# A change to a kernel

A Trainium2 kernel in Tile. Each change is traced through the code before it is run; then its result is given, and at the end why.

## The inputs

From the reference program:

~~~python
D_MODEL = 1024
BATCH = 1
SEQ = 2048
DEPTH = 1
GRID_W = 64
HEAD_DIM = 64
NA_HEADS = D_MODEL // 256
NA_WIDTH = NA_HEADS * HEAD_DIM
NA_KR_MAX = 8
NA_KC = 16
MLA_HEADS = D_MODEL // 128
MLA_NOPE = 64
MLA_ROPE = 32
MLA_V = 64
MLA_Q_RANK = 384
MLA_KV_RANK = 256
MLA_WIDTH = MLA_HEADS * MLA_V
ROPE_THETA = 10000.0
Q_BLOCK = 128
CONV_WIDTH = D_MODEL // 4
CONV_K = 3
D_MIX = NA_WIDTH + MLA_WIDTH + CONV_WIDTH
D_IN = 3 * NA_WIDTH + MLA_Q_RANK + MLA_KV_RANK + MLA_ROPE + 3 * CONV_WIDTH
OUT_GROUPS = D_MIX // HEAD_DIM
D_FF = -(-8 * D_MODEL // (3 * 256)) * 256
EPS = 1e-6
kernel_name = 'hybrid_na_mla_shortconv_encoder'
_drawn_inputs = setup_inputs
def setup_inputs(seed: int = 0) -> dict:
    key = jax.random.key(seed)
    ks = jax.random.split(key, 24)
    f32 = jnp.float32
    def dense(k, shape, fan_in, mult=1.0):
        return jax.random.normal(k, shape, f32) * (mult * fan_in ** -0.5)
    def gain(k, shape):
        return 1.0 + 0.05 * jax.random.normal(k, shape, f32)
    def small(k, shape, s):
        return s * jax.random.normal(k, shape, f32)
    L = DEPTH
    return {
        'x': jax.random.normal(ks[0], (BATCH, SEQ, D_MODEL), f32),
        'c': jax.random.normal(ks[1], (BATCH, D_MODEL), f32),
        'positions': jnp.broadcast_to(jnp.arange(SEQ, dtype=jnp.int32), (BATCH, SEQ)),
        'norm1_g': gain(ks[2], (L, D_MODEL)),
        'norm2_g': gain(ks[3], (L, D_MODEL)),
        'w_ada': dense(ks[4], (L, D_MODEL, 6 * D_MODEL), D_MODEL, 0.5),
        'b_ada': small(ks[5], (L, 6 * D_MODEL), 0.02),
        'w_in': dense(ks[6], (L, D_MODEL, D_IN), D_MODEL),
        'na_q_g': gain(ks[7], (L, HEAD_DIM)),
        'na_k_g': gain(ks[8], (L, HEAD_DIM)),
        'na_rpb': small(ks[9], (L, NA_HEADS, 2 * NA_KR_MAX - 1, 2 * NA_KC - 1), 0.05),
        'mla_q_a_g': gain(ks[10], (L, MLA_Q_RANK)),
        'mla_kv_a_g': gain(ks[11], (L, MLA_KV_RANK)),
        'mla_w_uq': dense(ks[12], (L, MLA_Q_RANK, MLA_HEADS * (MLA_NOPE + MLA_ROPE)), MLA_Q_RANK),
        'mla_w_ukv': dense(ks[13], (L, MLA_KV_RANK, MLA_HEADS * (MLA_NOPE + MLA_V)), MLA_KV_RANK),
        'mla_qn_g': gain(ks[14], (L, MLA_NOPE)),
        'mla_kn_g': gain(ks[15], (L, MLA_NOPE)),
        'mla_qr_g': gain(ks[16], (L, MLA_ROPE)),
        'mla_kr_g': gain(ks[17], (L, MLA_ROPE)),
        'conv_w': dense(ks[18], (L, CONV_K, CONV_WIDTH), CONV_K),
        'conv_b': small(ks[19], (L, CONV_WIDTH), 0.02),
        'out_norm_g': gain(ks[20], (L, D_MIX)),
        'w_out': dense(ks[21], (L, D_MIX, D_MODEL), D_MIX),
        'w_gu': dense(ks[22], (L, D_MODEL, 2 * D_FF), D_MODEL),
        'w_down': dense(ks[23], (L, D_FF, D_MODEL), D_FF),
    }
def setup_inputs(seed=0):
    import zlib
    import numpy as np
    out = dict(_drawn_inputs(seed))
    spreads = {}
    factors = {'norm1_g': 3.715,
     'norm2_g': 4.034,
     'na_q_g': 8.0,
     'na_k_g': 8.0,
     'na_rpb': 8.0,
     'mla_q_a_g': 8.0,
     'mla_kv_a_g': 5.076,
     'mla_qn_g': 8.0,
     'mla_kn_g': 8.0,
     'mla_qr_g': 8.0,
     'mla_kr_g': 8.0,
     'conv_b': 64.0,
     'out_norm_g': 4.079}
    for name, (base, spread) in spreads.items():
        noise = np.random.default_rng([zlib.crc32(name.encode()), seed]).standard_normal(out[name].shape)
        drawn = base * np.exp(spread * noise) if base else spread * noise
        out[name] = __import__('jax').numpy.asarray(drawn.astype(out[name].dtype))
    for name, factor in factors.items():
        out[name] = (out[name] * factor).astype(out[name].dtype)
    return out
~~~

## The kernel

This version passes the check below. Parts that the changes do not touch are left out, as marked.

~~~python
import math
from collections import deque
from contextlib import ExitStack
from functools import partial
import numpy as np
import concourse.bass as bass
import concourse.tile as tile
from concourse import mybir
from concourse.masks import make_identity
from concourse._compat import with_exitstack
F32 = mybir.dt.float32
F32R = mybir.dt.float32r
# ... lines 13 to 20 left out
P = 128
T = 2048
D = 1024
KD = D // P
CH = 512
NCH = T // CH
NTT = CH // P
# ... lines 28 to 30 left out
NOPE = 64
ROPE = 32
# ... lines 33 to 68 left out
def encoder_trunk(ctx: ExitStack, tc: tile.TileContext, x, cols, pos, inv, rg, ind, sel, b_ada, w_ada, w_adat, crow, w_in, w_conv3,
# ... lines 70 to 72 left out
    dma = nc.sync.dma_start
    const = ctx.enter_context(tc.tile_pool(name="const", bufs=1))
# ... lines 75 to 88 left out
    ident = const.tile([P, P], F32, name="ident")
# ... lines 90 to 100 left out
    a2 = const.tile([P, KD], F32, name="a2")
    b2 = const.tile([P, KD], F32, name="b2")
    g1b = const.tile([P, D], F32, name="g1b")
    g2b = const.tile([P, D], F32, name="g2b")
# ... lines 105 to 108 left out
    def rstd(dst, ssq, n, inv_n):
        g.tensor_scalar(dst, ssq, inv_n, EPS, ALU.mult, ALU.add)
        g.tensor_tensor(out=dst, in0=dst, in1=mh[:, 0:1].broadcast_to([P, n]), op=ALU.pow)
    with ExitStack() as c1:
        mk = lambda name, bufs, **kw: c1.enter_context(tc.tile_pool(name=name, bufs=bufs, reuse_waits="tile", **kw))
# ... lines 114 to 119 left out
        small = mk("small", 4)
# ... lines 121 to 125 left out
        ev = mk("ev", 2)
# ... lines 127 to 131 left out
            return banks["tp"].tile([P, CH], F32, name="tp")
# ... lines 133 to 156 left out
        def ada_rows(dst, c0, j):
            js = slice(j * CH, (j + 1) * CH)
            st = {}
            def load(k0):
                if k0 == 0:
                    dma(dst[:, js], b_ada[:, c0 + j * CH:c0 + (j + 1) * CH].broadcast_to([P, CH]))
                    st["acc"] = adacc.tile([P, CH], F32, name="acc")
                acc = st["acc"]
                wt = ada.tile([P, 2, CH], F32, name="wt")
                dma(wt, w_ada[k0 * P:(k0 + 2) * P, c0 + j * CH:c0 + (j + 1) * CH].rearrange("(k p) n -> p k n", p=P))
                for k in range(2):
                    ck = cact[:, k0 + k:k0 + k + 1]
                    if k0 + k == 0:
                        v.tensor_scalar(acc, wt[:, k], ck, None, ALU.mult)
                    else:
                        v.scalar_tensor_tensor(acc, wt[:, k], ck, acc, ALU.mult, ALU.add)
# ... lines 173 to 220 left out
        def split_w(raw, kk, n, eng=v):
# ... lines 222 to 238 left out
        def split_upto(n, eng=v):
# ... lines 240 to 249 left out
        side, slow, rare, ticks = deque(), deque(), deque(), [0]
# ... lines 251 to 261 left out
        def tok_major(ps, hT, nk, n, k, hi, lo):
            first, last = k == 0, k == nk - 1
# ... lines 264 to 278 left out
        def proj(hT, nk, n, before=None):
# ... lines 280 to 293 left out
        def split_scaled(tp, hi, lo, gcol, w=P):
# ... lines 295 to 298 left out
        def load_x(c, t, xt):
            xx = xp.tile([P, D], F32, name="xx")
# ... lines 301 to 315 left out
        def modulate(tp, hT, f, eng, scalar=False):
# ... lines 317 to 326 left out
        def p_cq(c, ps, then=None):
            cq = tm.tile([P, NTT, QR], F32, name="cq")
            ss = small.tile([P, NTT], F32, name="ssq")
# ... lines 330 to 335 left out
            rs = small.tile([P, NTT], F32, name="rsq")
# ... lines 337 to 340 left out
        def t_cq(c, cq, cqT):
            def flip(k):
                tp = transposes(lambda t: cq[:, t, k * P:(k + 1) * P], P)
                th = latq.tile([P, CH], F32R, name="cqh")
                tl = latq.tile([P, CH], F32R, name="cql")
                split_scaled(tp, th, tl, colt[:, C_QA + k:C_QA + k + 1])
                cqT.append((th, tl))
            side.extend(partial(flip, k) for k in range(QR // P))
        NKV = KVR + ROPE
        def p_ckv(c, hT):
            ps = proj(hT, KD, NKV)
            ckv = tm.tile([P, NTT, NKV], F32, name="ckv")
            ss = small.tile([P, 2 * NTT], F32, name="ssk")
            for t in range(NTT):
# ... lines 355 to 357 left out
                s.activation(junk[:, KVR:NKV], ckv[:, t, KVR:], AF.Square,
                             accum_out=ss[:, NTT + t:NTT + t + 1])
            rs = small.tile([P, 2 * NTT], F32, name="rsk")
# ... lines 361 to 374 left out
        def t_ckv(c, a, ckvT):
            ckv, kr = a
            csl = slice(c * CH, (c + 1) * CH)
            def flip(k):
                tp = transposes(lambda t: ckv[:, t, k * P:(k + 1) * P], P)
                th = lat.tile([P, CH], F32R, name="ckh")
                tl = lat.tile([P, CH], F32R, name="ckl")
                split_scaled(tp, th, tl, colt[:, C_KVA + k:C_KVA + k + 1])
                ckvT.append((th, tl))
# ... lines 384 to 392 left out
        def heads_norm(ps):
            qk = tm.tile([P, NTT, CH], F32, name="qk")
            ss = small.tile([P, NTT, 8], F32, name="ssn")
# ... lines 396 to 400 left out
            rs = small.tile([P, NTT, 8], F32, name="rsn")
# ... lines 402 to 409 left out
        def t_nqk(c, qk):
            csl = slice(c * CH, (c + 1) * CH)
            def flip(j):
                tp = transposes(lambda t: qk[:, t, j * P:(j + 1) * P], P)
                eh = ev.tile([P, CH], F32R, name="eh")
                el = ev.tile([P, CH], F32R, name="el")
                if j < 2:
                    tv = tp.rearrange("p (r a b) -> p a r b", a=4, b=16)
                    ehv = eh.rearrange("p (a r b) -> p a r b", a=4, b=16)
                    s.activation(ehv, tv, AF.Copy, scale=gnq)
                    tg = junkp.tile([P, CH], F32, name="hf", bufs=2)
                    v.tensor_scalar(tg.rearrange("p (a r b) -> p a r b", a=4, b=16), tv, gnq, None, ALU.mult)
                    g.tensor_tensor(out=el, in0=tg, in1=eh.bitcast(F32), op=ALU.subtract)
                else:
                    split_scaled(tp, eh, el, colt[:, C_NK:C_NK + 1])
                psl = slice((j % 2) * P, (j % 2 + 1) * P)
                dma((nqh if j < 2 else nkhd)[psl, csl], eh.bitcast(F32))
                dma((nql if j < 2 else nkld)[psl, csl], el.bitcast(F32))
# ... lines 428 to 438 left out
        def feat_major(ps, hT, k, hi, lo):
            first, last = k == 0, k == KD - 1
# ... lines 441 to 458 left out
        def conv(c, j, ps, gc=None):
            tok0 = c * CH
            ut = cv.tile([P, CH + 4], F32, name="ut")
            gb = cv.tile([P, CH + 2], F32, name="gb")
# ... lines 463 to 488 left out
        def p_uq(c, cqT, grp):
            ps = proj(cqT, QR // P, QR)
            ss = small.tile([P, 2, NTT * 4], F32, name="ssu")
# ... lines 492 to 504 left out
            rs = small.tile([P, 2, NTT * 4], F32, name="rsu")
# ... lines 506 to 521 left out
        def t_uq(c, a, grp):
            qn, qrr = a
            csl = slice(c * CH, (c + 1) * CH)
            def flip(j):
                tp = transposes(lambda t: qn[:, t, 2 * j:2 * j + 2].rearrange("p h d -> p (h d)"), P)
                eh = ev.tile([P, CH], F32R, name="eh")
                el = ev.tile([P, CH], F32R, name="el")
                split_scaled(tp, eh, el, colt[:, C_QN:C_QN + 1])
                psl = slice((grp * 2 + j) * P, (grp * 2 + j + 1) * P)
                dma(qnh[psl, csl], eh.bitcast(F32))
                dma(qnl[psl, csl], el.bitcast(F32))
# ... lines 533 to 544 left out
        def t_kn(c, kn):
            csl = slice(c * CH, (c + 1) * CH)
            def flip(j):
                tp = transposes(lambda t: kn[:, t, j * P:(j + 1) * P], P)
                eh = ev.tile([P, CH], F32R, name="eh")
                el = ev.tile([P, CH], F32R, name="el")
                split_scaled(tp, eh, el, colt[:, C_KN:C_KN + 1])
                psl = slice(j * P, (j + 1) * P)
                dma(knh[psl, csl], eh.bitcast(F32))
                dma(knl[psl, csl], el.bitcast(F32))
# ... lines 555 to 584 left out
        cb = adacc.tile([P, D], F32, name="cb")
        hT = []
        with ExitStack() as c0:
            for name, n in (("tp", 1), ("mm", 7)):
                banks[name] = c0.enter_context(tc.tile_pool(name=name + "0", bufs=n, reuse_waits="tile", space=PSUM))
            with tc.manual_schedule(engines={ET.PE, ET.Activation, ET.DVE, ET.Pool, ET.SP}):
                dma(cb, crow.broadcast_to([P, D]))
# ... lines 592 to 602 left out
                ada_cols(0, 0, wts.pop(0)[1], 1, a1, b1, C_N1)
# ... lines 604 to 606 left out
                for f in range(KD):
# ... lines 608 to 616 left out
                    if f + 1 < KD:
                        for e, wt in enumerate(wts.pop(f + 1)):
# ... lines 619 to 632 left out
        banks.update(tp=mk("ptp", 2, space=PSUM), mm=mk("pmm", 6, space=PSUM))
        rest = [lambda f=f, e=e: ada_cols(1, f, ada_load(1, f, e), e, a2, b2, C_N2)
                for f in range(KD) for e in range(2)]
        for d, c0 in ((g1b, 2 * D), (g2b, 5 * D)):
# ... lines 637 to 645 left out
        with tc.manual_schedule(engines={ET.PE, ET.SP}):
            for c in range(NCH):
                lastc = c == NCH - 1
# ... lines 649 to 655 left out
                if not lastc:
                    xn, hn = [], []
                    slow.extendleft([lambda xn=xn: scale_x(xn, stats_x(xn))]
                                    + [partial(load_x, c + 1, t, xn) for t in reversed(range(NTT))])
# ... lines 660 to 674 left out
                if c == 0:
                    rare.extend(rest)
# ... lines 677 to 681 left out
                if not lastc:
                    later(5 - len(side))
                    side.extend([partial(flip_h, xn, hn, KD)] * 5)
# ... lines 685 to 689 left out
            while rare:
                rare.popleft()()
    SC = QKD ** -0.5
    c4 = ctx.enter_context(ExitStack())
    mk4 = lambda name, bufs, **kw: c4.enter_context(tc.tile_pool(name=name, bufs=bufs, reuse_waits="tile", **kw))
    with ExitStack() as c3:
        mk3 = lambda name, bufs, **kw: c3.enter_context(tc.tile_pool(name=name, bufs=bufs, reuse_waits="tile", **kw))
# ... lines 697 to 699 left out
        def load_head(h):
# ... lines 701 to 706 left out
            ns, rs = slice(h * NOPE, (h + 1) * NOPE), slice(h * ROPE, (h + 1) * ROPE)
            dma(qh[:NOPE].bitcast(F32), qnh[ns])
            dma(qh[NOPE:QKD].bitcast(F32), qrh[rs])
# ... lines 710 to 712 left out
            dma(ql[NOPE:].bitcast(F32), qrl[rs])
# ... lines 714 to 722 left out
            ps = pmx.tile([P, 2, CH], F32, name="ps")
# ... lines 724 to 729 left out
        mla = [(h, qc) for h in range(MH) for qc in range(NCH)]
        mxs = {}
        with ExitStack() as c2:
            mk = lambda name, bufs, **kw: c2.enter_context(tc.tile_pool(name=name, bufs=bufs, reuse_waits="tile", **kw))
# ... lines 734 to 743 left out
            bias, nqs, vts, ots = {}, {}, {}, {}
# ... lines 745 to 751 left out
            def load_unit(r, cg):
                r0, nr = RWIN[r]
                c0, wc = CWIN[cg]
                nq = nqp.tile([P, NAH, P], F32R, name="nq")
                for e in range(2):
                    dma(nq[e * HD:(e + 1) * HD].bitcast(F32), heads_of((nqh, nql)[e], r * CH + cg * P, P))
                nqs[(r, cg)] = nq
# ... lines 759 to 763 left out
                vts[(r, cg)] = vt
                load_bias((RCAT[r], CCAT[cg]))
            def load_bias(key):
                if key not in bias:
# ... lines 768 to 770 left out
                    bias[key] = bt
            def scores(r, cg, h):
                r0, nr = RWIN[r]
                c0, wc = CWIN[cg]
                nkeys = nr * wc
                sp = pss.tile([P, CH], F32, name="sp")
                qs = nqs[(r, cg)][:, h]
# ... lines 778 to 780 left out
                sb = nw.tile([P, 480], F32, name="sb", bufs=5)
                mx = nsm.tile([P, 1], F32, name="mx")
                v.tensor_tensor_reduce(sb[:, :nkeys], sp[:, :nkeys], bias[(RCAT[r], CCAT[cg])][:, h], -1.0, 3.0e38, ALU.add, ALU.min, mx)
                pr = sb
                sm = nsm.tile([P, 1], F32, name="sm")
                s.activation(pr[:, :nkeys], sb[:, :nkeys], AF.Exp, scale=-1.0, bias=mx, accum_out=sm)
# ... lines 787 to 790 left out
            def kts(r, cg):
                nr, wc = RWIN[r][1], CWIN[cg][1]
                return [(i * wc, min(4, nr - i) * wc) for i in range(0, nr, 4)]
            def flip(r, cg, h, pr):
                kt = kts(r, cg)
                tp = pst.tile([P, CH], F32, name="tp")
                for j, (o, n) in enumerate(kt):
                    pe.transpose(out=tp[:n, j * P:(j + 1) * P], in_=pr[:, o:o + n], identity=ident)
                pt = nw.tile([P, 4, P], F32, name="pt", bufs=4)
                n0 = kt[0][1]
                nf = sum(1 for _, n in kt if n == n0)
                s.activation(pt[:n0, :nf], tp[:n0, :nf * P].rearrange("p (j q) -> p j q", q=P), AF.Copy)
                if nf < len(kt):
                    n = kt[-1][1]
                    s.activation(pt[:n, nf], tp[:n, nf * P:(nf + 1) * P], AF.Copy)
                return pt
            def values(r, cg, hp, pair):
                kt = kts(r, cg)
                op = pso.tile([P, CH], F32, name="op")
                for j, (o, n) in enumerate(kt):
                    for e, pt in enumerate(pair):
                        h = 2 * hp + e
                        pe.matmul(op[e * HD:(e + 1) * HD, :P], vts[(r, cg)][:n, j, h * HD:(h + 1) * HD], pt[:n, j],
                                  start=j == 0, stop=j == len(kt) - 1, skip_group_check=True)
                if cg == 0:
                    ots[hp] = nop.tile([P, CH], F32, name=f"ot{hp}")
                s.activation(ots[hp].rearrange("p (r q) -> p r q", q=GW)[:, :, cg * 16:(cg + 1) * 16],
                             op[:, :P].rearrange("p (r q) -> p r q", q=16), AF.Copy)
                if cg == 3:
                    dma(mixT[hp * P:(hp + 1) * P, r * CH:(r + 1) * CH], ots[hp])
            units = [(r, cg, h) for r in range(4) for cg in range(4) for h in range(NAH)]
            prs, pts = {}, {}
            S1, S2 = 3, 5
            M0 = len(units) - 22
            NKA = (len(raws) - 18, len(raws) - 4)
            with tc.manual_schedule(engines={ET.SP}):
                with tc.high_priority():
                    for c in range(NCH):
# ... lines 829 to 838 left out
                for i in range(len(units) + S2):
# ... lines 840 to 844 left out
                    if i < len(units):
                        r, cg, h = units[i]
                        with tc.issue_after(last_store[0].ins):
                            if h == 1 and 12 <= i + 4 < len(units):
                                load_unit(*units[i + 4][:2])
                            if (r, h) == (0, 0) and 1 <= cg < 3:
                                load_keys(1, cg + 1)
                            if (r, cg, h) == (2, 0, 0):
                                load_head(0)
                        prs[i] = scores(*units[i])
                    if 0 <= i - S1 < len(units):
                        pts[i - S1] = flip(*units[i - S1], prs.pop(i - S1))
                    w = i - S2
                    if 0 <= w < len(units) and w % 2:
                        r, cg, h = units[w]
                        values(r, cg, h // 2, (pts.pop(w - 1), pts.pop(w)))
                hds.append(mk3("hdb", 1, side="right"))
# ... lines 862 to 864 left out
        small = mk4("small3", 4)
        t2 = mk4("t2", 6)
        dwr = mk4("dwr", 4)
        c5 = ctx.enter_context(ExitStack())
        sqp = c5.enter_context(tc.tile_pool(name="sqp", bufs=1, reuse_waits="tile"))
        egp = c5.enter_context(tc.tile_pool(name="egp", bufs=2, reuse_waits="tile"))
        acp = c5.enter_context(tc.tile_pool(name="acp", bufs=2, reuse_waits="tile"))
# ... lines 872 to 877 left out
        def tmp(dt=F32):
            return t2.tile([P, CH], dt, name="t2")
# ... lines 880 to 884 left out
        for hf in range(2):
            it = tmp()
# ... lines 887 to 893 left out
        def wd_combos():
# ... lines 895 to 897 left out
            def load(k):
                for e, t in enumerate(blocks(k)):
                    r0 = (e // 2) * hr + k * P
                    dma(t, w_down[r0:r0 + P, (e % 2) * CH:(e % 2 + 1) * CH])
            load(0)
            for k in range(NFF // 2):
                if k + 1 < NFF // 2:
                    load(k + 1)
                b11, b12, b21, b22 = blocks(k)
                for i, (o, x0, x1) in enumerate(((b11, b12, b11), (b12, b22, b12), (b22, b22, b11), (b21, b21, b22))):
                    yield
                    g.tensor_tensor(out=o, in0=x0, in1=x1, op=ALU.subtract)
                    r0 = (0, 2, 1, 3)[i] * hr + k * P
                    dma(wdt[r0:r0 + P, :], o)
        def mix_in(c, pool, bank, res, adders, per, bper):
# ... lines 913 to 918 left out
            def load(f0):
                f1 = f0 + 2
                dma(mh_[:, f0:f1].bitcast(F32), halves(mixT[f0 * P:f1 * P, csl]))
            load(0)
            load(6)
            st = bank()
            raws, sqs = {}, []
            order = (0, 1, 6, 7, 2, 3, 4, 5)
            def stats():
                for e in range(4):
                    f, sq = sqs.pop(0)
                    pe.matmul(st[e * 32:e * 32 + 16], indf[:, f * 16:(f + 1) * 16], sq, start=f in order[:4],
                              stop=f in order[4:], skip_group_check=True)
            for i, f in enumerate(order):
                raw = mh_[:, f].bitcast(F32)
                raws[f] = raw
                sq = tmp()
                if c > 1:
                    g.tensor_tensor(out=sq, in0=raw, in1=raw, op=ALU.mult)
                else:
                    s.activation(sq, raw, AF.Square)
                sqs.append((f, sq))
                if i in (1, 3):
                    load(order[i + 3])
                if i % per == per - 1:
                    yield
                if i == 5:
                    stats()
            yield
            stats()
            yield
            v2 = tmp()
# ... lines 951 to 953 left out
            r2 = tmp()
            s.activation(r2[:16], e2, AF.Exp, scale=-0.5)
            yield
            w2 = tmp()
# ... lines 958 to 961 left out
            v.tensor_tensor(out=rhl[32:], in0=e2, in1=rhl[:16].bitcast(F32), op=ALU.subtract)
            yield
            yield
            for f in range(KD):
                if f % bper == 0:
                    yield
                ps = bank()
                pe.matmul(ps, selr[:, f * P:(f + 1) * P], rhl, start=True, stop=True)
                vv = tmp()
                v.scalar_tensor_tensor(vv, raws[f], colt[:, C_ON + f:C_ON + f + 1], ps, ALU.mult, ALU.mult)
                s.activation(mh_[:, f], vv, AF.Copy)
                adders[f % 2].tensor_tensor(out=ml_[:, f], in0=vv, in1=mh_[:, f].bitcast(F32), op=ALU.subtract)
            res.extend((mh_[:, f], ml_[:, f]) for f in range(KD))
        NP = T // P // 2
        def gather_max(u):
            m4 = mxp.tile([P, NTT], F32, name="m4")
            v.reduce_max(m4, mxs.pop(u), axis=AX.X)
            return m4
        def put_max(u, m4):
# ... lines 981 to 983 left out
            pe.transpose(out=tp[:NTT, :P], in_=m4, identity=ident)
# ... lines 985 to 993 left out
        def finish(u, tl):
            h, qc = u
            qsl = slice(qc * CH, (qc + 1) * CH)
            o = mo.tile([P, CH], F32, name="o", bufs=2)
# ... lines 998 to 1005 left out
        def sums(u, tl, stage):
# ... lines 1007 to 1015 left out
            elif stage == 2:
                tl["al"] = mo.tile([P, CH], F32R, name="al")
                g.tensor_tensor(out=tl["al"], in0=acc[:, 0], in1=tl["ah"].bitcast(F32), op=ALU.subtract)
# ... lines 1019 to 1022 left out
            else:
                s2 = ms.tile([1, CH], F32, name="s2")
                s.activation(s2, tl["sp"][:1], AF.Square, scale=math.sqrt(EPS))
                dma(s2d[h:h + 1, qc * CH:(qc + 1) * CH], s2)
# ... lines 1027 to 1037 left out
        def weights(u, kp, st, tl):
            p = pw.tile([P, 2, CH], F32, name="p32")
            s.activation(p, st, AF.Exp, scale=SC)
# ... lines 1041 to 1053 left out
        with tc.manual_schedule(engines={ET.PE, ET.Activation, ET.DVE, ET.Pool}):
            for n in range(0, nslots + 6, 2):
# ... lines 1056 to 1087 left out
                if u:
# ... lines 1089 to 1094 left out
                    if kp == 2 and m4 is not None:
# ... lines 1096 to 1101 left out
                if prev:
                    for stage, at in enumerate((0, 2, 2, 4, 4)):
                        if kp == at:
                            sums(prev, state[prev], stage)
                            if stage == 4:
                                last_acc = state[prev]["acc"]
                                del state[prev]
                if ui == len(mla) - 3 and kp == NP - 2:
                    mT = []
                    spare = pmx.tile([P, 2, CH], F32, name="ps")
                    nbank = iter(range(2 * KD))
                    side = mix_in(0, lambda n: tTa.tile([P, KD, CH], F32R, name=n), lambda: spare[:, next(nbank) % 2], mT, (v, g), 2, 1)
                    next(side)
                if tail and u:
                    next(side, None)
                if ui == len(mla) - 2 and kp == 0:
                    next(side)
                if ui == len(mla) - 1 and kp == 2 and u:
                    pre = [dw_load(w_out, 0, k0, KD, 0) for k0 in (0, 2)]
            for _ in side:
                pass
    PAIRS = NCH // 2
# ... lines 1124 to 1139 stand in the diff
        units.extend((len(stream) - 1, e) for e in range(n))
    def unit_split(raw, e):
        raw, kk = raw
        w = wsp.tile([P, 2, CH], F32R, name="whl")
        s.activation(w[:, 0], raw[:, e], AF.Copy)
        v.tensor_tensor(out=w[:, 1], in0=raw[:, e], in1=w[:, 0].bitcast(F32), op=ALU.subtract)
        return w
    ORDER = ("B11", "T2", "B21", "T3", "T1", "T4", "B22")
    LEFT = ("A11", "S2", "A12", "S3", "S1", "A22", "S4")
    def gate_load(f, u):
        raws = []
        for kh in range(2):
            raw = dwr.tile([P, KH, 2 * P], F32, name="draw")
            for j in range(2):
                c0 = u * FF + (j * NK + f) * P
                dma(raw[:, :, j * P:(j + 1) * P],
                    w_gu[kh * KH * P:(kh + 1) * KH * P, c0:c0 + P].rearrange("(k p) n -> p k n", p=P))
            raws.append(raw)
        return {"raw": raws}
    def gate_prep(st, e):
# ... lines 1160 to 1162 left out
        def comb(out, a, b, op):
            t = t2.tile([P, KH, P], F32, name="t2")
            g.tensor_tensor(out=t, in0=a, in1=b, op=op)
            st[out] = t
        if name == "T2":
            comb("T1", blocks["B12"], blocks["B11"], ALU.subtract)
            comb("T2", blocks["B22"], st["T1"], ALU.subtract)
        elif name == "T3":
            comb("T3", blocks["B22"], blocks["B12"], ALU.subtract)
        elif name == "T4":
            comb("T4", blocks["B21"], st["T2"], ALU.subtract)
        src = blocks.get(name)
        if src is None:
            src = st[name]
        w = wsp.tile([P, 2, KH, P], F32R, name="whl")
        s.activation(w[:, 0], src, AF.Copy)
        v.tensor_tensor(out=w[:, 1], in0=src, in1=w[:, 0].bitcast(F32), op=ALU.subtract)
# ... lines 1180 to 1185 left out
    for c in range(NCH):
        for half in range(2):
            for k0 in range(0, KD, 2):
                item(1, partial(dw_load, w_out, 0, k0, KD, half * CH), unit_split, 2)
    for p in range(PAIRS):
        for f in range(NK):
            if f or p:
                for u in range(2):
                    item(2, partial(gate_load, f, u), gate_prep, 7)
            else:
                for u in range(2):
                    item(2, partial(gate_load, f, u), gate_prep, 0)
                i = len(stream) - 2
                units.extend((i + u, e) for es in (range(3), range(3, 7)) for u in range(2) for e in es)
        for op, name in zip(LEFT, ORDER):
            w, r0, c0 = down_rows(name)
            for k0 in range(0, NK, 2):
                item(1, partial(dw_load, actd, act_row(p, op), k0, NK, 0), unit_split, 0)
                item(1, partial(dw_load, w, r0, k0, NK, c0), unit_split, 0)
                i = len(stream)
                units.extend((i - 2 + k, e) for e in range(min(2, NK - k0)) for k in range(2))
    taken = [0]
    AHEAD = 3
    def unit_next():
# ... lines 1210 to 1217 left out
        while len(loaded) < min(j, len(stream)):
            loaded.append(stream[len(loaded)][1]())
        while len(done) < min(i + 4, len(units)):
# ... lines 1221 to 1223 left out
            done.append(stream[k][2](loaded[k], e))
        return done[i]
    def step(side, n=1):
# ... lines 1227 to 1233 left out
    def three(ps, th, tl, wh, wl, first, last):
        pe.matmul(ps, th, wh, start=first, stop=False, skip_group_check=True)
        pe.matmul(ps, th, wl, start=False, stop=False, skip_group_check=True)
        pe.matmul(ps, tl, wh, start=False, stop=last, skip_group_check=True)
    pending = []
    def stores():
        while pending:
            dma(*pending.pop(0))
    def tokens(c, t):
        return slice(c * CH + t * P, c * CH + (t + 1) * P)
    def last_sums(acc, u):
        yield
        sp = bank()
        for e in range(2):
            pe.matmul(sp[:1], ones_f[:, 0:1], acc[:, e], start=e == 0, stop=e == 1)
        t = tmp()
        s.activation(t[:1], sp[:1], AF.Square, scale=math.sqrt(EPS))
        dma(s2d[u[0]:u[0] + 1, u[1] * CH:(u[1] + 1) * CH], t[:1])
    def out_proj(c, lhs, side, x1=None):
        for half in range(2):
            hs = slice(half * CH, (half + 1) * CH)
            ps = [bank() for _ in range(NTT)]
            xs = []
            for k in range(KD):
                w = unit_next()
                if k == 2:
                    stores()
                if k == 3:
                    for t in range(NTT):
                        xx = xsp.tile([P, CH], F32, name="xs") if x1 is None else x1[:, t, hs]
                        dma(xx, x[tokens(c, t), hs])
                        xs.append(xx)
                th, tl = lhs[k]
                for t in range(NTT):
                    sl = slice(t * P, (t + 1) * P)
# ... lines 1269 to 1279 stand in the diff
        yield
        ss = small.tile([P, NTT, 2], F32, name="ss3")
        for t in range(NTT):
            for hf in range(2):
                s.activation(tmp(), x1[:, t, hf * CH:(hf + 1) * CH], AF.Square, accum_out=ss[:, t, hf:hf + 1])
            if t % 2:
                yield
        s1 = small.tile([P, NTT], F32, name="s13")
        v.reduce_sum(s1, ss, axis=AX.X)
        rs = small.tile([P, NTT], F32, name="rs3")
        rstd(rs, s1, NTT, 1.0 / D)
        yield
        for t in range(NTT):
            v.tensor_scalar(x1[:, t], x1[:, t], rs[:, t:t + 1], None, ALU.mult)
        yield
        yield
        for f in range(KD):
            yield
            tp = bank()
            for t in range(NTT):
# ... lines 1300 to 1323 stand in the diff
        return blk.tile([P, KD, CH], F32, name=name)
    def hi_lo(S, op):
        if op not in S:
            name = PLACE[op]
            S[op] = (tTa if name in ("th", "tl") else blk).tile([P, 2, KH, CH], F32R, name=name)
        return S[op]
    def put(S, op, k, src):
# ... lines 1331 to 1337 stand in the diff
            yield
            t = tmp()
# ... lines 1340 to 1365 stand in the diff
            if k % 2:
                yield
        for k in range(KH):
            put(S, "S4", k, s4[k])
            if k % 2:
                yield
    def operands(p, S):
        for k in range(KH):
            a = []
            for i in range(2):
                for j in range(2):
                    t = tmp()
                    f, c = j * KH + k, 2 * p + i
                    dma(t, h2d[f * P:(f + 1) * P, c * CH:(c + 1) * CH])
                    a.append(t)
            a11, a12, a21, a22 = a
            for _ in range(4):
                yield
            put(S, "A11", k, a11)
            put(S, "A12", k, a12)
            yield
            put(S, "A22", k, a22)
            g.tensor_tensor(out=a22, in0=a21, in1=a22, op=ALU.add)
            yield
            put(S, "S1", k, a22)
            g.tensor_tensor(out=a21, in0=a11, in1=a21, op=ALU.subtract)
            yield
            put(S, "S3", k, a21)
            g.tensor_tensor(out=a22, in0=a22, in1=a11, op=ALU.subtract)
            yield
            put(S, "S2", k, a22)
            g.tensor_tensor(out=a12, in0=a12, in1=a22, op=ALU.subtract)
            yield
            put(S, "S4", k, a12)
            for _ in range(4):
                yield
    def gate_set(S, after, side, lead):
        def prod(ps, op, first):
            w = unit_next()
            d = hi_lo(S, op)
            for k in range(KH):
                th, tl = d[:, 0, k], d[:, 1, k]
                pe.matmul(ps, w[:, 0, k], th, start=first and k == 0, stop=False, skip_group_check=True)
                pe.matmul(ps, w[:, 0, k], tl, start=False, stop=False, skip_group_check=True)
                pe.matmul(ps, w[:, 1, k], th, start=False, stop=k == KH - 1, skip_group_check=True)
        a = bank()
        prod(a, "A11", True)
        if lead:
            step(side, 2)
        p1 = ev.tile([P, CH], F32, name="ev")
        s.activation(p1, a, AF.Copy)
        b = bank()
        prod(b, "S2", True)
        u2 = ev.tile([P, CH], F32, name="ev")
        v.tensor_tensor(out=u2, in0=p1, in1=b, op=ALU.add)
        step(side, 2 if lead else 1)
        prod(a, "A12", False)
# ... lines 1423 to 1425 left out
        yield
        prod(b, "S3", False)
        u3 = ev.tile([P, CH], F32, name="ev")
        v.tensor_tensor(out=u3, in0=p1, in1=b, op=ALU.add)
        step(side)
        c = bank()
        prod(c, "S1", True)
        v.tensor_tensor(out=u3, in0=u3, in1=c, op=ALU.add)
        after(1, 1, u3)
        prod(b, "A22", False)
        v.tensor_tensor(out=p1, in0=p1, in1=b, op=ALU.add)
        after(1, 0, p1)
        step(side)
        prod(c, "S4", False)
        v.tensor_tensor(out=u2, in0=u2, in1=c, op=ALU.add)
        after(0, 1, u2)
    def gate_up(p, f, S, side):
        gates, outs = {}, {}
        def gate(i, j, t):
            if (i, j) == (0, 0):
                gates[i, j] = ev.tile([P, CH], F32, name="ev")
# ... lines 1447 to 1453 left out
        sets = [gate_set(S, gate, side, f + p == 0), gate_set(S, up, side, f + p == 0)]
        if f + p == 0:
            next(sets[0])
            next(sets[1])
            drain(early)
# ... lines 1459 to 1461 left out
        for _ in sets[1]:
            pass
        a11, a12, a21, a22 = outs[0, 0], outs[0, 1], outs[1, 0], outs[1, 1]
        def out(op, t):
            r0 = act_row(p, op) + f * P
            pending.append((actd[r0:r0 + P, :], t))
        def comb(op, x0, x1, kind, eng):
            t = xsp.tile([P, CH], F32, name="xs")
            eng.tensor_tensor(out=t, in0=x0, in1=x1, op=kind)
            out(op, t)
            return t
        out("A11", a11)
        out("A22", a22)
        comb("S3", a11, a21, ALU.subtract, v)
        t = comb("S1", a21, a22, ALU.add, g)
        t = comb("S2", t, a11, ALU.subtract, v)
        out("A12", a12)
        comb("S4", a12, t, ALU.subtract, v)
    def down(p, side):
        pool = {n: [dnp.tile([P, CH], F32, name=f"{n}{t}") for t in range(NTT)] for n in ("p1", "u2", "u3")}
# ... lines 1482 to 1489 stand in the diff
                    continue
                ks = ((k - 1, *held), (k, a, w)) if end and k == NK - 1 else ((k, a, w),)
                for t in range(NTT):
# ... lines 1493 to 1501 stand in the diff
                        dma(xx, x1d[tokens(2 * p + i, t), j * CH:(j + 1) * CH])
                        xs.append(xx)
                        if (i, j) == (0, 1):
# ... lines 1505 to 1542 stand in the diff
        def mix(c):
            mTs[c] = []
            alloc = lambda n: (tTa if c % 2 == 0 else blk).tile([P, KD, CH], F32R, name=n if c % 2 == 0 else f"m{'hl'.index(n[1])}")
            return mix_in(c, alloc, bank, mTs[c], (v, g), 2, 2)
        S = {}
        x1a = block("q0").rearrange("p (t h) n -> p t (h n)", h=2)
        out_proj(0, mTs[0], [last_sums(last_acc, mla[-1]), mix(1)], x1a)
        x1b = block("q1").rearrange("p (t h) n -> p t (h n)", h=2)
        h0 = block("q2")
# ... lines 1552 to 1575 stand in the diff
            dma(ap, {"mixT": mixT, "s2d": s2d}[name])
def _bias_tables(rpb):
    rows = T // GW
    outs = []
    for rc in range(3):
        rgi = (0, 1, 3)[rc]
        for cc in range(3):
            cgi = (0, 1, 3)[cc]
            r0, nr = RWIN[rgi]
            c0, wc = CWIN[cgi]
            rq = np.arange(8)[:, None, None, None] + 8 * rgi
            cq = np.arange(16)[None, :, None, None] + 16 * cgi
            rk = np.arange(nr)[None, None, :, None] + r0
            ck = np.arange(wc)[None, None, None, :] + c0
            rs = np.clip(rq - 4, 0, rows - 8)
            cs = np.clip(cq - 8, 0, GW - 16)
            ok = (rk >= rs) & (rk < rs + 8) & (ck >= cs) & (ck < cs + 16)
            dr = np.clip(rk - rq + 7, 0, 14)
            dc = np.clip(ck - cq + 15, 0, 30)
            ok, dr, dc = np.broadcast_arrays(ok, dr, dc)
            t = np.where(ok[None], rpb[:, dr, dc], np.float32(NEG)).astype(rpb.dtype)
            outs.append(t.reshape(rpb.shape[0], 128, nr * wc).transpose(1, 0, 2).reshape(128, -1))
# ... lines 1598 to 1604 left out
def _layout(i):
# ... lines 1606 to 1612 left out
    return {
# ... lines 1614 to 1622 left out
        "w_adat": np.ascontiguousarray(np.concatenate([z["w_ada"][0][:, :2 * D], z["w_ada"][0][:, 3 * D:5 * D]], axis=1).T),
        "crow": z["c"],
        "w_in": z["w_in"][0][:, :1440],
        "w_conv3": z["w_in"][0][:, 1440:].reshape(D, 3, 2, P).transpose(0, 2, 1, 3).reshape(D, 6 * P),
# ... lines 1627 to 1633 left out
def kernel(**inputs):
# ... lines 1635 to 1638 left out
    for name, a in _layout(inputs).items():
        a = np.ascontiguousarray(a)
        arrays[f"in_{name}"] = a
        args.append(nc.dram_tensor(f"in_{name}", a.shape, mybir.dt.from_np(a.dtype), kind="ExternalInput").ap())
    o = nc.dram_tensor("out_0", (T, D), F32, kind="ExternalOutput").ap()
# ... lines 1644 to 1646 left out
    return r.results[0]["out_0"].reshape(1, T, D)
~~~

## The check

Each version is built for the chip and then run in the instruction-level simulator with its race detector on. The run must end, and the outputs must be finite and agree with the reference within bounds. A version can fail by a data race, a semaphore race, a deadlock, NaN or inf, wrong values, a read of memory that it has not written, or a refusal by the build. The simulator fills memory that was never written with NaN and refuses most reads of bytes that still belong to an earlier tile. Tile gives a tile its slot at its first write; tiles of one tag take their slots in the order in which the code first writes them, while other ready work may be reordered; a deadlock over slots is found when the kernel is built. The race detector takes semaphore waits and drains, with what follows from them, as order. Queue order serves between TensorE's matmuls and transposes, except in the row-tile case below; on another engine it does not order a compute instruction's write after an earlier compute instruction's read, whatever the distance. It also counts as data races, when nothing orders them, two engines on one PSUM bank and 32-partition quadrant, reads included; two matmuls from different row tiles of one tiling mode into one bank and quadrant; and two Pool instructions in which different Q7 cores both read or both write the same 16 partitions, the cores being counted from each operand's start partition. A wait on an engine's compute instruction covers its earlier compute instructions. Most reads of SBUF or PSUM bytes last written under another tensor's name are refused, padding included.

## Change 1, to the kernel above

~~~diff
--- before.py
+++ after.py
@@ -1124,16 +1124,16 @@
     KH = KD // 2
     NK = NFF // 2
     mq = lambda name, bufs, **kw: c4.enter_context(tc.tile_pool(name=name, bufs=bufs, reuse_waits="tile", side="right", **kw))
-    blk = mq("blk", 1)
     wsp = mq("wsp", 6)
     xsp = mq("xs", 4)
+    blk = mq("blk", 1)
     bankp = mk4("bank", 8, space=PSUM)
     bank = lambda: bankp.tile([P, CH], F32, name="bk")
     x1d = scratch([T, D], "x1d")
     h2d = scratch([D, T], "h2d")
     actd = scratch([PAIRS * 7 * NK * P, CH], "actd")
-    ss2 = small.tile([P, 2 * NTT, 2], F32, name="ss2", bufs=1)
-    rs2 = small.tile([P, 2 * NTT], F32, name="rs2", bufs=1)
+    ss2 = small.tile([P, NTT, 2], F32, name="ss2", bufs=1)
+    rs2 = small.tile([P, NTT], F32, name="rs2", bufs=1)
     stream, loaded, units, done = [], list(pre), [], []
     def item(raws, load, prep, n):
         stream.append((raws, load, prep))
@@ -1269,11 +1269,11 @@
                     three(ps[t], th[:, sl], tl[:, sl], w[:, 0], w[:, 1], k == 0, k == KD - 1)
                 step(side)
             for t in range(NTT):
-                eg = egp.tile([P, CH], F32, name="eg")
+                eg = tmp() if c == NCH - 1 else egp.tile([P, CH], F32, name="eg")
                 v.tensor_tensor(out=eg, in0=ps[t], in1=g1b[:, hs], op=ALU.mult)
                 g.tensor_tensor(out=xs[t], in0=xs[t], in1=eg, op=ALU.add)
-                if x1 is None:
-                    s.activation(eg, xs[t], AF.Square, accum_out=ss2[:, (c - 2) * NTT + t, half:half + 1])
+                if c == 2:
+                    s.activation(eg, xs[t], AF.Square, accum_out=ss2[:, t, half:half + 1])
                 pending.append((x1d[tokens(c, t), hs], xs[t]))
         drain(side)
     def norm2(x1, h):
@@ -1300,24 +1300,43 @@
                 pe.transpose(out=tp[:, t * P:(t + 1) * P], in_=x1[:, t, f * P:(f + 1) * P], identity=ident)
             s.activation(h[:, f], tp, AF.Identity, scale=a2[:, f:f + 1], bias=b2[:, f:f + 1])
     def norm2_later():
-        s1 = small.tile([P, 2 * NTT], F32, name="s12", bufs=1)
+        s1 = small.tile([P, NTT], F32, name="s12", bufs=1)
         v.reduce_sum(s1, ss2, axis=AX.X)
-        rstd(rs2, s1, 2 * NTT, 1.0 / D)
+        rstd(rs2, s1, NTT, 1.0 / D)
+        def load(i, half):
+            xa = n2.tile([P, CH], F32, name="n2")
+            dma(xa, x1d[tokens(2, i), half * CH:(half + 1) * CH])
+            return xa
+        def flip(i, half, xa):
+            tp = bank()
+            for j in range(KH):
+                pe.transpose(out=tp[:, j * P:(j + 1) * P], in_=xa[:, j * P:(j + 1) * P], identity=ident)
+            h = n2.tile([P, KH, P], F32, name="n2")
+            for j in range(KH):
+                f = half * KH + j
+                s.activation(h[:, j], tp[:, j * P:(j + 1) * P], AF.Identity, scale=a2[:, f:f + 1], bias=b2[:, f:f + 1])
+            pending.append((h2d[half * CH:(half + 1) * CH, tokens(2, i)].rearrange("(j p) n -> p j n", p=P), h))
         for i in range(2 * NTT):
+            if i < NTT:
+                rs = rs2[:, i:i + 1]
+            else:
+                ss = small.tile([P, 2], F32, name="ss4")
+                rs = small.tile([P, 1], F32, name="rs4")
+                for half in range(2):
+                    xa = load(i, half)
+                    yield
+                    s.activation(n2.tile([P, CH], F32, name="n2"), xa, AF.Square, accum_out=ss[:, half:half + 1])
+                s1 = small.tile([P, 1], F32, name="s14")
+                v.tensor_tensor(out=s1, in0=ss[:, 0:1], in1=ss[:, 1:2], op=ALU.add)
+                rstd(rs, s1, 1, 1.0 / D)
+                yield
             for half in range(2):
-                xa = n2.tile([P, CH], F32, name="n2")
-                dma(xa, x1d[tokens(2, i), half * CH:(half + 1) * CH])
+                xa = load(i, half)
                 yield
-                v.tensor_scalar(xa, xa, rs2[:, i:i + 1], None, ALU.mult)
-                yield
-                tp = bank()
-                for j in range(KH):
-                    pe.transpose(out=tp[:, j * P:(j + 1) * P], in_=xa[:, j * P:(j + 1) * P], identity=ident)
-                h = n2.tile([P, KH, P], F32, name="n2")
-                for j in range(KH):
-                    f = half * KH + j
-                    s.activation(h[:, j], tp[:, j * P:(j + 1) * P], AF.Identity, scale=a2[:, f:f + 1], bias=b2[:, f:f + 1])
-                pending.append((h2d[half * CH:(half + 1) * CH, tokens(2, i)].rearrange("(j p) n -> p j n", p=P), h))
+                v.tensor_scalar(xa, xa, rs, None, ALU.mult)
+                if i < NTT:
+                    yield
+                flip(i, half, xa)
                 yield
     PLACE = {"A11": "th", "S2": "tl", "A12": "q1", "S3": "m0", "S1": "m1", "A22": "q0", "S4": "q2"}
     def block(name):
@@ -1331,7 +1350,7 @@
         d = hi_lo(S, op)
         s.activation(d[:, 0, k], src, AF.Copy)
         v.tensor_tensor(out=d[:, 1, k], in0=src, in1=d[:, 0, k].bitcast(F32), op=ALU.subtract)
-    def first_early(S, h0, h1):
+    def first_early(S, s4, h0, h1):
         for k in range(KH):
             put(S, "A11", k, h0[:, k])
             put(S, "A12", k, h0[:, KH + k])
@@ -1340,26 +1359,23 @@
             g.tensor_tensor(out=t, in0=h1[:, k], in1=h1[:, KH + k], op=ALU.add)
             g.tensor_tensor(out=t, in0=t, in1=h0[:, k], op=ALU.subtract)
             put(S, "S2", k, t)
+            s4.append(ev.tile([P, CH], F32, name="ev"))
+            g.tensor_tensor(out=s4[k], in0=h0[:, KH + k], in1=t, op=ALU.subtract)
             yield
-    def first_late(S, h0, h1):
+    def first_late(S, s4, h0, h1):
         for k in range(KH):
             t = tmp()
-            g.tensor_tensor(out=t, in0=h0[:, k], in1=h1[:, k], op=ALU.subtract)
+            (g if k % 2 else v).tensor_tensor(out=t, in0=h0[:, k], in1=h1[:, k], op=ALU.subtract)
             put(S, "S3", k, t)
             yield
-        a22, s4 = [], []
-        s2 = hi_lo(S, "S2").bitcast(F32)
+        a22 = []
         for k in range(KH):
             t = tmp()
-            g.tensor_tensor(out=t, in0=h1[:, k], in1=h1[:, KH + k], op=ALU.add)
+            (g if k % 2 else v).tensor_tensor(out=t, in0=h1[:, k], in1=h1[:, KH + k], op=ALU.add)
             put(S, "S1", k, t)
             t = xsp.tile([P, CH], F32, name="xs")
             s.activation(t, h1[:, KH + k], AF.Copy)
             a22.append(t)
-            t = ev.tile([P, CH], F32, name="ev")
-            g.tensor_tensor(out=t, in0=h0[:, KH + k], in1=s2[:, 0, k], op=ALU.subtract)
-            g.tensor_tensor(out=t, in0=t, in1=s2[:, 1, k], op=ALU.subtract)
-            s4.append(t)
             yield
         for k in range(KH):
             put(S, "A22", k, a22[k])
@@ -1482,8 +1498,11 @@
         p1, u2, u3 = pool["p1"], pool["u2"], pool["u3"]
         four = lambda: [bank() for _ in range(NTT)]
         xs = []
+        jobs = deque()
         def prod(ps, first, at=None, end=False):
             for k in range(NK):
+                if jobs and k:
+                    jobs.popleft()()
                 a, w = unit_next(), unit_next()
                 if end and k == NK - 2:
                     held = a, w
@@ -1493,9 +1512,9 @@
                     sl = slice(t * P, (t + 1) * P)
                     for kk, a, w in ks:
                         three(ps[t], a[:, 0, sl], a[:, 1, sl], w[:, 0], w[:, 1], first and kk == 0, kk == NK - 1)
-                if k == 4:
+                if k == 6:
                     stores()
-                if k == 7 and at:
+                if k == 8 and at:
                     i, j = at
                     for t in range(NTT):
                         xx = xsp.tile([P, CH], F32, name="xs")
@@ -1505,38 +1524,37 @@
                             v.tensor_tensor(out=u2[t], in0=u2[t], in1=g2b[:, CH:], op=ALU.mult)
                             g.tensor_tensor(out=xx, in0=xx, in1=u2[t], op=ALU.add)
                 step(side)
-        def add(dst, x0, ps):
-            for t in range(NTT):
+        def put_out(t, i, j, e, src, eng):
+            v.tensor_tensor(out=e[t], in0=src[t], in1=g2b[:, j * CH:(j + 1) * CH], op=ALU.mult)
+            xx = xs.pop(0)
+            eng.tensor_tensor(out=xx, in0=xx, in1=e[t], op=ALU.add)
+            pending.append((out[tokens(2 * p + i, t), j * CH:(j + 1) * CH], xx))
+        def leave(dst, x0, ps, i=None, j=None):
+            def one(t):
                 v.tensor_tensor(out=dst[t], in0=x0[t], in1=ps[t], op=ALU.add)
-        def put_out(i, j, src):
-            gb = g2b[:, j * CH:(j + 1) * CH]
-            for t in range(NTT):
-                e = u3[t] if src is a else u2[t] if src is c else src[t]
-                v.tensor_tensor(out=e, in0=src[t], in1=gb, op=ALU.mult)
-                xx = xs.pop(0)
-                (v if src is c and t % 2 else g).tensor_tensor(out=xx, in0=xx, in1=e, op=ALU.add)
-                pending.append((out[tokens(2 * p + i, t), j * CH:(j + 1) * CH], xx))
-        c = None
+                if i is not None:
+                    put_out(t, i, j, dst, dst, g)
+            jobs.extend(partial(one, t) for t in range(NTT))
+        last = p == PAIRS - 1
         a = four()
         prod(a, True)
         for t in range(NTT):
             s.activation(p1[t], a[t], AF.Copy)
         b = four()
         prod(b, True)
-        add(u2, p1, b)
+        leave(u2, p1, b)
         prod(a, False, (0, 0))
-        put_out(0, 0, a)
+        jobs.extend(partial(put_out, t, 0, 0, u3, a, g) for t in range(NTT))
         prod(b, False)
-        add(u3, p1, b)
+        leave(u3, p1, b)
         c = four()
         prod(c, True, (1, 1))
-        add(u3, u3, c)
-        put_out(1, 1, u3)
+        leave(u3, u3, c, 1, 1)
         prod(b, False, (1, 0))
-        add(p1, p1, b)
-        put_out(1, 0, p1)
-        prod(c, False, (0, 1), p == PAIRS - 1)
-        put_out(0, 1, c)
+        leave(p1, p1, b, 1, 0)
+        prod(c, False, (0, 1), last)
+        for t in range(NTT):
+            put_out(t, 0, 1, u2, c, v if last and t % 2 else g)
         drain(side)
     with tc.manual_schedule(engines={ET.PE, ET.SP}):
         mTs = {0: mT}
@@ -1552,24 +1570,23 @@
         out_proj(1, mTs[1], [norm2(x1a, h0), mix(2)], x1b)
         h1 = block("q0")
         out_proj(2, mTs[2], [norm2(x1b, h1), mix(3)])
-        out_proj(3, mTs[3], [first_early(S, h0, h1)])
+        s4 = []
         c5.close()
         for p in range(PAIRS):
             with ExitStack() as cg:
                 ev = cg.enter_context(tc.tile_pool(name=f"ev{p}", bufs=10, reuse_waits="tile"))
-                side = []
+                side, early = [], []
                 if p == 0:
                     n2 = cg.enter_context(tc.tile_pool(name="n2", bufs=2, reuse_waits="tile"))
-                    side = [norm2_later()]
-                    early = [first_late(S, h0, h1)]
+                    out_proj(3, mTs[3], [first_early(S, s4, h0, h1)])
+                    side, early = [norm2_later()], [first_late(S, s4, h0, h1)]
                 for f in range(NK):
                     gate_up(p, f, S, early if f + p == 0 else side)
                 drain(side)
             with ExitStack() as cd:
                 dnp = cd.enter_context(tc.tile_pool(name=f"dn{p}", bufs=1, reuse_waits="tile"))
-                last = p == PAIRS - 1
                 S = {}
-                down(p, [] if last else [operands(p + 1, S)])
+                down(p, [] if p == PAIRS - 1 else [operands(p + 1, S)])
                 stores()
     if dbg:
         for name, ap in dbg.items():
~~~

### Trace

1. The diff in order.
 - Pools: `blk` opens after `wsp` and `xsp`. `ss2` and `rs2` shrink to NTT.
 - `out_proj`: `eg` for c = 3 comes from `t2`. The squares are kept only for c = 2.
 - `norm2_later`: helpers `load` and `flip`. Blocks i ≥ 4 load both halves and square them into an `n2` tile for their own statistic, under new tags `ss4`, `rs4`, `s14`.
 - `first_early`/`first_late`: the S4 tiles are made early from `ev`, and some subtracts move to Vector.
 - `down`: the evacuations become `jobs`, popped at k ≥ 1. `stores()` moves from k 4 to 6, the `xs` loads from 7 to 8.
 - Tail: `out_proj(3)` runs after `c5.close()`, with `ev0` and `n2` open.

2. Constants. D_FF = 2816, NFF = 22, NK = 11, KD = 8, KH = 4, NTT = 4, NCH = 4.

3. Does anything still use the pools of `c5` after its close? `acp` feeds `last_sums`, which `out_proj(0)` drains. `egp` is replaced by `eg = tmp() if c == NCH - 1`. No printed line after the close names `sqp`.

4. Can `eg` starve in `t2`, which has 6 slots? At the last unit of `out_proj(3)`, `min(i + 4, len(units))` prepares three gate units, e = 0 to 2 of u = 0, so T1 and T2 are held. Four slots remain for four `eg` tiles, each released after the Pool add. T1 and T2 depend on weight loads, not on `eg`. No cycle appears.

5. Is S4 right, and is it written before it is read? `s4[k]` is h0[KH+k] minus `t`, where `t` is S2 at that point; `put` only reads `t`. Four `ev` tiles stay live into `gate_up`, where two sets add `p1` and `u2` each and `gates[0, 0]` adds one: 9 of the 10 slots. `first_late` fills S4 in q2 only after its S3 loop has read h0. The new Vector subtracts take SBUF operands that start at partition 0.

6. Statistics. For c = 2 the accumulators write all of `ss2[:, 0:4, 0:2]`, so `reduce_sum` sees no unwritten column. For i ≥ 4, both columns of `ss4` are written before `v.tensor_tensor(out=s1, ...)`, and `rstd(rs, s1, 1, 1.0 / D)` fills `rs4`. The new tags cost a few hundred bytes at most.

7. `jobs` in `down`. Four jobs queued after one product are popped at k = 1..4 of the next.
 - u2 = p1 + b is traced during the second product on `a`, before `prod(b, False)` accumulates.
 - The put_out of `a` is traced during `prod(b, False)`, before `c = four()` needs those four of the eight banks.
 - u3 = p1 + b falls in `prod(c, True)`, u3 + c in the next b product, and p1 + b in the last c product.
 - Stores at k = 6 flush before the loads at k = 8 retake the four `xs` slots.
 Each accumulator is read before its next accumulation.

8. Do stores at k = 6 come after a load of the last `actd` rows? Row block f = 10 is pending when `down(0)` starts, and its load is stream item 10 of the product. At k = 6 the two units lie in items 6 and 7. Whether item 10 is already loaded depends on `unit_next`, lines 1210 to 1217, left out. This stays open.

9. `n2` has 2 slots and one tag. Its SP instructions are loads and, through `pending`, stores, and SP is under `manual_schedule`, so they keep code order. How soon must the store of `h` be emitted? For i < 4, with flip in step s: step s+1 loads xa, s+3 writes the next `h`, and s+4 loads again, which needs the old `h` stored. The flush may fall anywhere in four step boundaries.

10. For i ≥ 4 the steps are: A load; B square of half 0 into a new `n2` tile, then load of half 1; C second square and `rstd`; D load; E scale and flip; F load; G scale and flip. That is seven. After G the slots hold `h` and the dead xa. A takes the xa slot. In B the square's output needs a slot while its input holds one, so it must take that of `h`, and the load in the same step comes next in the tag. If no `stores()` runs between G and B, SP reaches that load before the store of `h`: the load waits for the square, the square for the store, and the store stands behind the load. The margin is now two boundaries.

11. Which steps are these? Blocks 0 to 3 take 24 steps, the last flip being step 24. Block 4 starts at step 25, so G falls at 31, 38 and 45 (and at 52, after which no load follows). `norm2_later` gets its steps from `gate_set` for f ≥ 1. The printed lines give three per set: after S2, S3 and A22. Steps 24, 31, 38 and 45 are positions 3, 1, 2 and 3 of a set.

12. Does a flush fall in every window? No `stores()` stands in the printed body of `gate_set` or at the end of `gate_up`. Lines 1423 to 1425, 1447 to 1453 and 1459 to 1461 are left out. One flush before the yield, say, lies between positions 1 and 2. That serves positions 1 and 3, but a flip at position 2 (step 38) needs one at 2|3 or 3|1. Any single fixed place per set misses one of the three positions. With a fourth step per set the positions are 4, 3, 2, 1, and one place again misses some. Only more frequent flushing closes this. The old spacing needed one flush in four boundaries, which one per set would supply.

13. Flips at E have three boundaries before the next A load, so one flush per three-step set covers them. The transposes of `flip` wait only on xa and a bank, so the Tensor queue adds no further edge.

14. Weighing. `down`, S4 and the statistics close by their lines. Two spots depend on unseen lines: item 10 in `unit_next`, and the flush rate in `gate_up`. The second comes first, because a cycle over slots is found when the kernel is built. The squares in `n2` together with the shortened yields tighten the margin from four steps to two and sweep through every phase of the set. A slot deadlock on the `n2` tag is the likelier outcome, short of certain because the placement of `stores()` is not printed.

Verdict before the run: it deadlocks (chance of passing: 39 in 100).

### Result

The version deadlocked.

~~~text
DeadlockException: Deadlock detected!
Tile n2_17219 (needed by I-17220, InstActivation from kernel.py::1328) is waiting for a slot of tag 'n2' (without tag= or offset=, a tile's tag is its name) of pool 'n2' (bufs=2); all of that tag's slots are held by n2_17105, n2_17181.
If the tiles on a line above must be live at the same time, raise bufs= for their tag or give some of them another tag.
  line 1661, in kernel: with tile.TileContext(nc, schedule_with_timeline_sim=True) as tc:
~~~

## Trying a fix

Step 10 found this. Line 1328 is the square into `n2.tile`; `n2_17219` is its output, and `n2_17105` and `n2_17181` fit the unstored `h` and the loaded `xa`. A repair can put the store of `h` ahead of the block's first load in SP order, at any phase of the set.

~~~diff
--- before.py
+++ after.py
@@ -1321,4 +1321,5 @@
                 rs = rs2[:, i:i + 1]
             else:
+                stores()
                 ss = small.tile([P, 2], F32, name="ss4")
                 rs = small.tile([P, 1], F32, name="rs4")
~~~

Each block from `i` = 4 now flushes both pending `h` stores before its first load, so both squares and both flips find a slot wherever the set's own flush stands. The flush waits only on work emitted earlier and adds no tile and no yield. The open risk is step 8: if `unit_next` loads stream item 10 before `stores()` at `k` 6, the last `actd` rows would be read before they are written. Chance of passing: 69 in 100.

The patched version produced NaN or inf.

~~~text
NonfiniteError: actd_13775 has 65536 nan elements, 100%
~~~

### A second try, on top of the first

The deadlock is gone; a second fault that it hid now shows. The message counts 65536 NaN in `actd_13775`, which is 128 × 512: one row block, all of it unwritten. At the end of the gate loop the row block of `f` = 10 is only in `pending`, and `down` has no earlier flush than its own `stores()`. That row block is stream item 10 of the first product. At `k` = 6 the units come from items 6 and 7, and `unit_next` loads ahead before `stores()` is reached, so likely item 10 is read there. The change set this off by moving the flush from 4 to 6. A repair must emit the stores before that load. At 4 the units come from items 4 and 5, the position that passed before, and all four jobs are already popped.

~~~diff
--- before.py
+++ after.py
@@ -1514,5 +1514,5 @@
                     for kk, a, w in ks:
                         three(ps[t], a[:, 0, sl], a[:, 1, sl], w[:, 0], w[:, 1], first and kk == 0, kk == NK - 1)
-                if k == 6:
+                if k == 4:
                     stores()
                 if k == 8 and at:
~~~

The flush at `k` = 4 precedes the load of item 10 as it did in the passing version. The fourth job is popped at the top of `k` = 4, so every output tile is in `pending` by then, and the `xs` loads at `k` = 8 still find their slots stored. The stores may wait on that last job, whose inputs were all emitted earlier, so no cycle follows. What remains is a further hidden fault in the rearranged tail. Chance of passing: 87 in 100.

The patched version passed the check.

The run confirms that both faults are gone in the simulator; the patched version was not run on a chip. It cures them. The first hunk keeps the squares and the shortened yields, and no run tested the second alone. The first try asks for the store of `h` ahead of the block's first load; for the cycle in the message alone, ahead of the load of half 1, the block's second, would do, since that load is the one behind the square in the tag. The second gives up the flush's move from `k` 4 to 6; a `stores()` between the gate loop and `down`, which no run tried, could have kept it. That item 10 is read ahead of the flush at `k` 6 rests on left-out lines of `unit_next`, as the try's "likely" says.

## Why change 1 failed

On a queue kept in code order, a load must not be emitted before a store that its slot waits for, directly or through the tiles of its tag that come before it. Here the load of half 1 waits for the square, the square for the slot of `h`, and the store that frees `h` stands behind the load. The two slots of one tag and the manual SP order make this rule decide the case. Before the change no square used `n2`, and a store had four step boundaries instead of two.

The second fault is a matter of order in the code. A read of DRAM rows gets its data only from a store that the code emits before it; a store still in `pending` gives the load nothing to wait for. The flush at `k` = 4 stood ahead of the load of the last `actd` rows and protected it.

On a chip. The build stops while the instructions are being ordered, so no program exists and nothing reaches a chip.

The trace in hindsight. The forecast was right. Step 10 decided it. Its seven steps per block and step 11's 24 for blocks 0 to 3 and flips at 31, 38 and 45 recount correctly. Steps 11 and 12 rested on left-out lines for the steps per set and the place of the flush; the result shows that some window was missed, not which. Step 12 is too strong in "Only more frequent flushing closes this": a tag of their own for the squares would also take the square out of the cycle.

Step 8 was left open, and the first try's run bears its concern out: with the flush at `k` = 6 a row block of `actd` came back NaN, and with the flush at 4 the patched version passed.

To carry over. When a new tile joins a tag whose other tiles are freed by a deferred store on a manually ordered queue, count the steps from the write of the tile that the store frees to the next load that must follow the new tile, and see that a flush falls between them for every phase of the generator against the flush. When a flush moves later, check also which prefetched load reads what it stores.
